# A change to a kernel

A Trainium2 kernel in raw Bass. Each change is traced through the code before it is run; then its result is given, and at the end why.

## The inputs

From the reference program:

~~~python
D_MODEL = 1024
BATCH = 1
SEQ = 512
DEPTH = 1
GRID_W = 64
CTX_LEN = 256
N_MIX_GROUPS = 4
D_GROUP = D_MODEL // N_MIX_GROUPS
D_MIX = N_MIX_GROUPS * D_GROUP
A_HEADS = 4
A_QK = 32
A_V = D_GROUP // A_HEADS
Q_BLOCK = 128
ROPE_BASE = 10000.0
B_HEADS = 4
B_DIM = D_GROUP // B_HEADS
WIN_R = 8
WIN_C = 16
POOL_SIZES = (2, 4, 8, 16)
POOL_CH = D_GROUP // len(POOL_SIZES)
HY_CH = D_GROUP
HY_ORDER = 2
HY_SHORT = 3
HY_BANDS = 16
HY_EMB = 1 + 2 * HY_BANDS
HY_HIDDEN = 64
HY_SIN_FREQ = 1.0
HY_MIN_DECAY = math.log(1e-2) / 1.5
HY_MAX_DECAY = math.log(1e-2) / 0.3
D_IN = 2 * A_HEADS * 2 * A_QK + A_HEADS * A_V + 3 * B_HEADS * B_DIM + D_GROUP + (HY_ORDER + 1) * HY_CH
N_EXPERTS = 16
N_EXPERT_GROUPS = 4
TOPK_GROUPS = 1
TOP_K = 2
D_EXPERT = 512
EPS = 1e-6
F32 = jnp.float32
DEPTH_2 = 2
N_META = 16
BLOCK = 128
META_PAD = BLOCK - N_META
RMS_EPS = 1e-6
NEG_INF = -1e30
LRU_WIDTH = D_MODEL // 2
LRU_HEADS = 8
LRU_BLOCK_W = LRU_WIDTH // LRU_HEADS
CONV_W = 4
LRU_C = 8.0
def setup_inputs(seed=0):
    out = dict(first_inputs(seed))
    for name, value in second_inputs(seed + 1).items():
        if name != "x":
            out[name + "_2"] = value
    return out
def setup_inputs(seed=0):
    import zlib
    import numpy as np
    out = dict(_drawn_inputs(seed))
    spreads = {}
    factors = {'a_lambda': 8.0,
     'b_rpb': 8.0,
     'mix_norm_ab_2': 3.708,
     'lru_b_a_2': 44.077,
     'lru_b_i_2': 32.54,
     'q_norm_2': 8.0,
     'k_norm_2': 8.0,
     'attn_sinks_2': 200.0,
     'mix_norm_ret_2': 75.863,
     'lru_conv_b_2': 4.927,
     'ffn_norm_2': 8.0}
    for name, (base, spread) in spreads.items():
        noise = np.random.default_rng([zlib.crc32(name.encode()), seed]).standard_normal(out[name].shape)
        drawn = base * np.exp(spread * noise) if base else spread * noise
        out[name] = jnp.asarray(drawn.astype(out[name].dtype))
    for name, factor in factors.items():
        out[name] = (out[name] * factor).astype(out[name].dtype)
    return out
~~~

## The kernel

This version passes the check below. Parts that the changes do not touch are left out, as marked.

~~~python
import math
from contextlib import ExitStack
import concourse.bass as bass
from concourse import mybir
ALU = mybir.AluOpType
ACT = mybir.ActivationFunctionType
AX_X = mybir.AxisListType.X
F32 = mybir.dt.float32
U32 = mybir.dt.uint32
I32 = mybir.dt.int32
P = 128
D = 1024
KT = D // P
S = 512
C = 256
META = 16
T2 = META + S
HALF2 = T2 // 2
NKEY = C + S
ST = S // P
NKT = NKEY // P
GRID = 64
WIN_R, WIN_C = 8, 16
HEADS = 4
DH = 64
EXPERTS = 16
FF = 2816
FFT = FF // P
# ... lines 29 to 35 left out
HALF = S // 2
# ... lines 37 to 73 left out
    at, out = 0, {}
# ... lines 75 to 79 left out
    def __init__(self, banks, order, after, released, order_step=0, free_step=0):
        self.bank, self.banks, self.order, self.after, self.released = banks[0], banks, order, after, released
        self.order_step, self.free_step = order_step, free_step
class Banks:
# ... lines 84 to 88 left out
    def take(self, *banks):
        after = sorted({self.last[b] for b in banks if self.last[b] is not None})
        first = banks[0]
        self.releases[first] += 1
        p = Product(banks, self.order, after, self.releases[first])
        for b in banks:
            self.last[b] = (first, self.releases[first])
        self.order += 1
        return p
# ... lines 98 to 108 left out
        for bank in set(pattern):
# ... lines 110 to 134 left out
FF_PAIRS, FF_LOOPED, FF_BODY = FFT - 1, 12, 6
FF_HALF = FFT // 2
# ... lines 137 to 140 left out
def plan():
# ... lines 142 to 162 left out
    r["aq"] = b.many(1)
    r["hy_f", 1] = b.many(4)
    r["aq"] += b.many(1)
    r["hy_i", 1] = b.many(2)
# ... lines 167 to 196 stand in the diff
    r["ms_2"], = b.many(1)
    r["mod2"] += b.many(1)
# ... lines 199 to 237 left out
    for n, halves in ((0, 2), (1, 1)):
# ... lines 239 to 245 left out
        if n == 0:
# ... lines 247 to 255 left out
            heads = [[b.take(seven_banks(j)[i]) for j in range(2)] for i in (P1, P2)]
            tails = [[b.take(x) for x in seven_banks(j)[P6:]] for j in range(2)]
            r["ret_out"] = [[heads[0][j], heads[1][j], *tails[j]] for j in range(2)]
# ... lines 259 to 265 stand in the diff
AFTER_QK = [("xr", 0), ("xr", 1), ("qk_sw", 4), ("qk_sw", 0), ("xr", 2), ("qk_sw", 1), ("qk_sw", 2), ("xr", 3), ("qk_sw", 3)]
def swa_keys(t):
# ... lines 268 to 295 left out
def two_blocks(nc, d):
# ... lines 297 to 300 left out
    with ExitStack() as ctx:
        def sb(name, *shape):
            return ctx.enter_context(nc.sbuf_tensor(name, [P, *shape], F32))
        def sem(name):
            return ctx.enter_context(nc.semaphore(name))
        weights_and_work = sb("weights_and_work", RING * TILE + 23552)
        ring = weights_and_work[:, 0:RING * TILE].rearrange("p (r t) -> p r t", r=RING)
        arena = weights_and_work[:, RING * TILE:RING * TILE + 23552]
        x = sb("residual", KT, T2)
        h_flat = sb("normed", KT * NKEY)
        mix = sb("mixed", KT, T2)
# ... lines 312 to 315 left out
        ps = ctx.enter_context(nc.psum_tensor("products", [P, 8, 512], F32))
# ... lines 317 to 324 left out
        def piece(of, at, *shape):
            n = math.prod(shape)
            v = of[:, at:at + n]
            if len(shape) == 2:
                v = v.rearrange("p (a b) -> p a b", a=shape[0])
            if len(shape) == 3:
                v = v.rearrange("p (a b c) -> p a b c", a=shape[0], b=shape[1])
            if len(shape) == 4:
                v = v.rearrange("p (a b c e) -> p a b c e", a=shape[0], b=shape[1], c=shape[2])
            return v
        con_flat = const[:, :]
        ident, ones, head_ones = con("ident"), con("ones"), con("head_ones")
        eps, eps_squared = tiny[:, 0:1], tiny[:, 1:2]
# ... lines 338 to 346 left out
        neg_lam = tiny[:, 180:181]
        sub_g = tiny[:, 181:182]
        neg_max = piece(tiny, 182, 2, 4)
        row_sum = piece(tiny, 190, 2, 4)
        row_inv = piece(tiny, 198, 2, 4)
# ... lines 352 to 363 left out
        sub_ms, sub_ln, sub_rs = (tiny[:, a:a + HEADS] for a in (428, 432, 436))
# ... lines 365 to 392 left out
        bias = piece(arena, 17656, HEADS, 15, GRID)
# ... lines 394 to 396 left out
        aq = piece(arena, 0, 2, S)
        ak = piece(arena, 1024, 2, NKEY)
# ... lines 399 to 410 stand in the diff
        pool_u = piece(arena, 9216, 2, S + 16)
        pool_s = [piece(arena, 10272 + 1056 * i, 2, S + 16) for i in range(4)]
# ... lines 413 to 415 left out
        mix_flat = mix[:, :, :].rearrange("p k t -> p (k t)")
        rows = piece(mix_flat, 0, ST, D)
# ... lines 418 to 429 left out
        key = arena[:, 17568:17568 + EXPERTS]
# ... lines 431 to 444 left out
        order, first, landing_e = (arena[:, a:a + EXPERTS] for a in (15640, 15656, 15672))
# ... lines 446 to 515 left out
        bank_free = [sem(f"bank_free_{i}") for i in range(8)]
# ... lines 517 to 529 left out
        h_ready = sem("h_ready")
        mod1_ready = sem("mod1_ready")
# ... lines 532 to 540 stand in the diff
        zero_set, results_zeroed, last_set = sem("zeros_set"), sem("results_zeroed"), sem("last_job_one_hot_set")
        rows_stored, places, gather_set, result_set = (sem(n) for n in (
# ... lines 543 to 569 left out
        def bank(p, n=512):
            return ps[:, p.bank, 0:n]
        def wide(p, n):
            return ps[:, p.bank:p.bank + len(p.banks), :].rearrange("p b n -> p (b n)")[:, 0:n]
# ... lines 574 to 579 left out
        def ready(eng, p, it=None):
            eng.wait_ge(done, plus(p.order + 1, p.order_step, it))
        def read(eng, p, it=None):
            eng.wait_ge(bank_free[p.bank], plus(p.released, p.free_step, it))
        def read_last(eng, p, turns):
            eng.wait_ge(bank_free[p.bank], p.released + p.free_step * (turns - 1))
        def bcast(ap, axis, n):
            a = ap.unsqueeze(axis)
            shape = list(a.shape)
            shape[axis] = n
            return a.to_broadcast(shape)
# ... lines 591 to 599 left out
            def link(self, ins):
                ins.then_inc(self.step, 1)
                self.n += 1
                self.eng.wait_ge(self.step, plus(self.n, self.per, self.it))
# ... lines 604 to 610 left out
        def _(sp):
# ... lines 612 to 656 left out
            def first_of(e, i):
# ... lines 658 to 662 left out
                else:
                    ready(sp, r["w_out"][2 * (i - RING + 4) + 1])
# ... lines 665 to 671 stand in the diff
                for i in range(RING - 4, RING):
                    first_of(e, i)
# ... lines 674 to 792 left out
        def _(pe):
            made = [0]
            tile_no = [0]
            def fill(p, it=None):
                for b, v in p.after:
                    pe.wait_ge(bank_free[b], plus(v, p.free_step, it))
            def finish(p, ins):
                assert p.order == made[0], (p.order, made[0])
                made[0] += 1
                ins.then_inc(done, 1)
# ... lines 803 to 808 left out
            def begin(ins):
                ins.then_inc(begun, 1)
# ... lines 811 to 896 left out
            def group_sums(sq, p, n, base):
                fill(p)
                for k in range(KT):
                    pe.wait_ge(squares, base + k + 1)
                    o = 32 * (k % 4)
                    m = pe.matmul(ps[o:o + 32, p.bank, 0:n], ones[:, 0:32], sq[:, k, 0:n], start=(k < 4), stop=(k >= 4),
                                  skip_group_check=True)
# ... lines 904 to 931 left out
            def hyena():
# ... lines 933 to 937 left out
                def turned(o):
                    for part in range(2):
                        for tt in range(2):
                            p = r["hy_t", o][2 * part + tt]
                            fill(p)
                            for c in range(2):
                                pe.wait_ge(folded, 4 * o + 2 * c + part + 1)
                                at = HALF * part + tt * P
                                m = pe.transpose(ps[:, p.bank, c * P:(c + 1) * P], fold[:, c, at:at + P], ident)
                            finish(p, m)
# ... lines 948 to 959 left out
                def inverse(o):
                    for c in range(2):
                        p = r["hy_i", o][c]
                        fill(p)
                        for part in range(2):
                            for kt in range(ST):
                                if c == 0 and part == 0:
                                    pe.wait_ge(spec_ready, ST * o + kt + 1)
                                of = (part + kt // 2) % 2
# ... lines 969 to 987 left out
            def projections():
# ... lines 989 to 1003 left out
                for t in range(NKT):
                    token_major(r["v"][t], lambda k, t=t: h1[:, k, t * P:(t + 1) * P], w, P, t == NKT - 1)
# ... lines 1006 to 1011 left out
            def token_major(p, acts, w, n_tok, last, it=None):
                fill(p, it)
                for k in range(KT):
                    m = pe.matmul(ps[0:n_tok, p.bank, :], acts(k), w[k // 2][:, k % 2, :], start=(k == 0), stop=(k == KT - 1))
                    if last and k % 2 == 0:
# ... lines 1017 to 1066 stand in the diff
                    p = r["out_1", m]
                    n = out_1_at(m)
                    if k == 0:
                        pe.wait_ge(landed[n % RING], 16 * (n // RING + 1))
                        fill(p)
                    w = ring[:, n % RING, :].rearrange("p (m k c) -> p m k c", m=2, k=4)
# ... lines 1073 to 1115 stand in the diff
                pe.wait_ge(mod_read, 16)
                pe.wait_ge(mod_added, 16)
                for n, part in enumerate(parts):
                    for i in range(8):
                        m = pe.matmul(ps[:, p.bank, 8 * n + i:8 * n + i + 1], acc2[:, part, i * P:(i + 1) * P], ones[:, 0:1],
# ... lines 1121 to 1128 stand in the diff
                    p = r["w_out"][i]
                    fill(p)
                    for k in range(4):
                        m = pe.matmul(bank(p), w[:, i % 2, k], mix[:, k, 0:S], start=(k == 0), stop=(k == 3))
                        if i % 2 == 0 and k == 0:
                            begin(m)
                    finish(p, m)
            def router():
# ... lines 1137 to 1141 left out
                for k in range(KT):
                    o = 32 * (k % 4)
                    pe.wait_ge(h_ready, 2 * KT + k + 1)
                    m = pe.matmul(ps[o:o + 32, p.bank, :], router_w[:, k, :], h2[:, k, 0:S], start=(k < 4), stop=(k >= 4),
                                  skip_group_check=True)
# ... lines 1147 to 1187 left out
            def experts():
# ... lines 1189 to 1200 left out
                with pe.Fori(0, n_jobs) as it:
                    landing = pe.value_load(landing_i[0:1, bass.ds(it, 1)], min_val=16, max_val=16 * EXPERTS)
                    pe.wait_ge(job_turned, it * 2 + 2)
                    for side in range(2):
                        for pair in range(4):
                            s = slots[4 * side + pair]
                            pe.wait_ge(e_landed[s], landing)
                            for k in (2 * pair, 2 * pair + 1):
                                at = 512 * (k % 2)
                                for b in range(2):
                                    m = pe.matmul(ps[UNIT * b:UNIT * (b + 1), side, :], job_t[:, k, UNIT * b:UNIT * (b + 1)],
                                                  expert_w[b][:, s, at:at + 512], start=(k == 0), stop=(k == KT - 1),
                                                  skip_group_check=True)
# ... lines 1214 to 1221 left out
                    for k in range(4):
# ... lines 1223 to 1226 left out
                        for half in range(2):
                            for b in range(2):
                                m = pe.matmul(ps[UNIT * b:UNIT * (b + 1), 4 + half, :], hid_t[:, k, UNIT * b:UNIT * (b + 1)],
                                              expert_w[b][:, s, half * 512:(half + 1) * 512], start=(k == 0), stop=(k == 3),
                                              skip_group_check=True)
# ... lines 1232 to 1305 left out
                def scores(i):
                    if i == len(GROUPS):
                        return
                    t, a = GROUPS[i]
                    q0, nq = swa_queries(t)
                    p = r["swa_s", i]
                    fill(p)
                    for hh in range(4):
                        j, kv = 2 * a + hh // 2, hh % 2
                        o = DH * kv
                        for col, key, n in swa_keys(t):
                            m = pe.matmul(ps[0:nq, hh, col:col + n], qk[o:o + DH, j, q0:q0 + nq], qk[o:o + DH, 4, key:key + n],
                                          start=True, stop=True)
                    finish(p, m)
# ... lines 1320 to 1534 left out
                def first(g):
                    w.append([k8(weights("ret_out", at[g] + i)) for i in range(4)])
                    return product(r["ret_out"][g][P1], 8, n, lambda k: w[g][0][:, k], lambda k: ret_y[:, k, 0:n], fresh=True)
                def second(g):
                    product(r["ret_out"][g][P2], 8, n, lambda k: w[g][1][:, k], lambda k: ret_y[:, 8 + k, 0:n], fresh=True)
# ... lines 1540 to 1584 left out
        def _(act):
# ... lines 1586 to 1598 left out
            def copy(p, out, src, scale=1.0, it=None):
                ready(act, p, it)
                act.activation(out, src, ACT.Copy, scale=scale).then_inc(bank_free[p.bank], 1)
            def filters():
# ... lines 1603 to 1612 left out
                for tt in range(ST):
                    read(act, r["f_h3"][2 * tt])
                    read(act, r["f_h3"][2 * tt + 1])
                    act.activation(f_sq[:, tt], filt[:, tt], ACT.Square).then_inc(filter_sq, 1)
# ... lines 1617 to 1620 left out
            def modulation():
# ... lines 1622 to 1624 left out
                act.activation(rstd[:, 0:S], bank(p), ACT.Ln, bias=eps, scale=1.0 / 32).then_inc(bank_free[p.bank], 1)
                q = r["f_norm"]
                ready(act, q)
                act.activation(conv_rs, ps[:, q.bank, 0:4], ACT.Ln, bias=eps, scale=1.0 / 32).then_inc(bank_free[q.bank], 1)
                read(act, p)
                act.activation(rstd[:, 0:S], rstd[:, 0:S], ACT.Exp, scale=-0.5).then_inc(rstd_ready, 1)
                read(act, q)
                act.activation(conv_rs, conv_rs, ACT.Exp, scale=-0.5).then_inc(filter_rs, 1)
# ... lines 1633 to 1637 left out
            def hyena():
# ... lines 1639 to 1642 left out
                def turned(o):
                    for tt, p in enumerate(r["hy_t", o]):
                        copy(p, sig_t[:, tt // 2, tt % 2], bank(p, 256))
# ... lines 1646 to 1655 left out
                act.activation(rstd[:, T2:T2 + C], bank(p, C), ACT.Ln, bias=eps, scale=1.0 / 32).then_inc(bank_free[p.bank], 1)
                read(act, p)
                act.activation(rstd[:, T2:T2 + C], rstd[:, T2:T2 + C], ACT.Exp, scale=-0.5).then_inc(rstd_ready, 1)
# ... lines 1659 to 1661 left out
                for k in range(KT):
                    act.wait_ge(scaled, KT + k + 1)
                    act.activation(h1[:, k, 0:C], h1[:, k, 0:C], ACT.Identity, bias=mod1[:, k, 1:2]).then_inc(h_ready, 1)
# ... lines 1665 to 1680 left out
            def attentions():
                act.wait_ge(lam_arg, 1)
                act.activation(lam_t[:, 66:68], lam_t[:, 64:66], ACT.Exp).then_inc(lam_exp, 1)
                def exps(s, kind):
                    if s == len(STEPS):
                        return
                    p = r["scores", s, kind]
                    act.wait_ge(max_a if kind == "A" else max_b, s + 1)
                    for c in range(2 if kind == "A" else 1):
                        i = c if kind == "A" else 2
                        to, of = (prob_a[:, c], wide(p, 2 * NKEY)[:, c * NKEY:(c + 1) * NKEY]) if kind == "A" else (prob_b, wide(p, NKEY))
                        ins = act.activation(to, of, ACT.Exp, bias=neg_max[:, s % 2, i:i + 1], accum_out=row_sum[:, s % 2, i:i + 1])
                    ins.then_inc(bank_free[p.bank], 1)
                def turned(s, kind):
# ... lines 1695 to 1733 stand in the diff
                for k in range(KT):
                    act.wait_ge(scaled, 2 * KT + k + 1)
                    act.activation(h2[:, k, 0:S], h2[:, k, 0:S], ACT.Identity, bias=mod2[:, 8 + k:9 + k]).then_inc(h_ready, 1)
                copy(r["router"], logit_parts, bank(r["router"]))
                for i, p in enumerate(r["rows"]):
                    if i == 1:
                        read(act, r["logits"])
                        act.activation(rt[1], rt[0], ACT.Exp).then_inc(route_exp, 1)
                    copy(p, rows[:, i // 2, (i % 2) * 512:(i % 2 + 1) * 512], bank(p))
                act.activation(meta_sq, x[:, :, 0:META], ACT.Square, scale=D ** -0.5).then_inc(meta_squared, 1)
                act.wait_ge(gain_sq_set, 1)
                act.activation(gain_root, gain_sq, ACT.Ln, scale=1.0 / D).then_inc(gain_logs, 1)
                root([r["ms_meta"]], [(T2, META)], rstd)
                act.wait_ge(gain_logs, 1)
                act.activation(gain_root, gain_root, ACT.Exp, scale=0.5).then_inc(gain_roots, 1)
            def experts():
                act.wait_ge(jobs_ready, 1)
                n_jobs = act.value_load(n_jobs_i[0:1, 0:1], min_val=MIN_JOBS, max_val=MAX_JOBS)
                def turned(at, it):
                    for h in range(2):
                        act.wait_ge(rows_turned, plus(at + h, 2, it))
                        act.activation(job_t[:, 4 * h:4 * h + 4], ps[:, 2 + h, :].rearrange("p (k t) -> p k t", k=4), ACT.Copy)\
                           .then_inc(job_turned, 1)
                turned(1, None)
                with act.Fori(0, n_jobs) as it:
# ... lines 1759 to 1763 left out
                    for h in range(2):
                        act.activation(job_out[:, h], ps[:, 4 + h, :], ACT.Copy, scale=gate_t[:, bass.ds(it, 1)]).then_inc(y_ready, 1)
            def ab_in():
                act.wait_ge(gain_roots, 1)
                for k in range(KT):
                    read(act, r["moe_out"][k])
                    act.activation(mix[:, k, 0:S], x[:, k, META:T2], ACT.Square, scale=gain_root[:, k:k + 1]).then_inc(squares, 1)
# ... lines 1771 to 1773 left out
                act.activation(rstd[:, 0:S], bank(p), ACT.Ln, bias=eps_squared, scale=1.0 / 32).then_inc(bank_free[p.bank], 1)
                read(act, p)
                act.activation(rstd[:, 0:S], rstd[:, 0:S], ACT.Exp, scale=-0.5).then_inc(rstd_ready, 1)
                squares_of(x[:, :, META:T2], mix, S)
                for i in QK_ORDER:
                    copy_halves(r["qk"][i], qk[:, i])
                    read(act, r["qk"][i])
                    act.activation(qk_sq[:, i], qk[:, i], ACT.Square, scale=DH ** -0.5).then_inc(qk_sqr, 1)
# ... lines 1782 to 1786 left out
                for i in QK_ORDER:
                    p = r["qk_ms"][i]
                    ready(act, p)
                    act.activation(halves_of(qk_rs[:, i]), both_halves(p), ACT.Ln, bias=eps).then_inc(bank_free[p.bank], 1)
                for i in QK_ORDER:
                    read(act, r["qk_ms"][i])
                    act.activation(qk_rs[:, i], qk_rs[:, i], ACT.Exp, scale=-0.5).then_inc(rstd_ready, 1)
                act.wait_ge(lru_y, 1)
                act.activation(lru_t[:, 4:8], lru_t[:, 0:4], ACT.Exp, scale=-1.0).then_inc(lru_e, 1)
# ... lines 1796 to 1807 left out
            def lru_gains():
                act.wait_ge(lru_cr, 1)
                for i in range(4):
                    read(act, r["lru"][i, 0])
                    act.activation(g_a[:, i], g_r[:, i], ACT.Exp, scale=lru_c[:, i:i + 1]).then_inc(lru_act, 1)
# ... lines 1813 to 1823 left out
            def swa():
                swa_exps(0)
                for i, (t, a) in enumerate(GROUPS):
                    nq = swa_queries(t)[1]
                    n = len(swa_chunks(t))
                    for hh, p in enumerate(r["swa_t", i]):
                        ready(act, p)
                        to = prob2_t[:, hh, :].rearrange("p (c q) -> p c q", c=3)
                        of = ps[:, p.bank, 0:384].rearrange("p (c q) -> p c q", c=3)
# ... lines 1833 to 1979 left out
        def _(dve):
# ... lines 1981 to 2074 left out
            def hyena():
# ... lines 2076 to 2112 left out
                def gated(o):
                    for c, p in enumerate(r["hy_i", o]):
# ... lines 2115 to 2123 left out
                        else:
                            tt_(mix[:, 6 + c, 0:HALF], sig[:, 0:HALF], by[:, 0:HALF], ALU.mult)
                            tt_(mix[:, 6 + c, S - 1:HALF - 1:-1], sig[:, HALF:S], by[:, HALF:S], ALU.mult).then_inc(mixed, 1)
# ... lines 2127 to 2135 left out
                for k in range(KT):
                    stt(h1[:, k, 0:C], h1[:, k, 0:C], gain1[:, k, 1:2], rstd[:, T2:T2 + C], ALU.mult, ALU.mult).then_inc(scaled, 1)
                filtered(1)
                gated(1)
            def fold_of(of, c):
                tt_(fold[:, c, 0:HALF], of[:, 0:HALF], of[:, HALF:S], ALU.add).then_inc(folded, 1)
                tt_(fold[:, c, HALF:S], of[:, 0:HALF], of[:, HALF:S], ALU.subtract).then_inc(folded, 1)
            def projections():
# ... lines 2144 to 2184 left out
                link(ts(sub_g, par("subln_g"), 1.0 - LAM_INIT, None, ALU.mult))
                for i, p in enumerate(r["pool_w"]):
                    ready(dve, p)
                    ts(mix[:, 4 + i, 0:S], bank(p), par("pool_scale")[:, i:i + 1], None, ALU.mult).then_inc(bank_free[p.bank], 1)
            def attentions():
                def maxima(s, kind):
                    if s == len(STEPS):
                        return
                    t, h = STEPS[s]
                    p = r["scores", s, kind]
                    ready(dve, p)
                    if kind == "A":
                        dve.tensor_reduce(neg_max[:, s % 2, 0:2], wide(p, 2 * NKEY).rearrange("p (c k) -> p c k", c=2), AX_X, ALU.max,
# ... lines 2198 to 2221 stand in the diff
                link(tt_(neg_lam, lam_t[:, 67:68], lam_t[:, 66:67], ALU.subtract))
                link(ts(neg_lam, neg_lam, -LAM_INIT, None, ALU.add))
                maxima(0, "B")
                def take_out(m):
                    p = r["out_1", m]
                    ready(dve, p)
# ... lines 2228 to 2246 stand in the diff
                ready(dve, p)
                for n, part in enumerate(parts):
# ... lines 2249 to 2252 left out
            def first_out():
                modulation_2(0, (0,))
                for i, p in enumerate(r["w_out"]):
# ... lines 2256 to 2258 left out
                    link(stt(xi, part_out[i], mod2[:, i:i + 1], xi, ALU.mult, ALU.add))
                    ready(dve, p)
                    stt(xi, bank(p), mod2[:, i:i + 1], xi, ALU.mult, ALU.add).then_inc(bank_free[p.bank], 1)
# ... lines 2262 to 2264 left out
            def router():
# ... lines 2266 to 2288 left out
                tt_(shifted, lg, bcast(col[0], 2, EXPERTS), ALU.subtract).then_inc(bank_free[p.bank], 1)
# ... lines 2290 to 2338 left out
                HALF = EXPERTS // 2
                for b in range(2):
                    of = slice(b * HALF, (b + 1) * HALF)
# ... lines 2342 to 2514 left out
                def maxima(i):
                    t, a = GROUPS[i]
                    nq, (col, _, n) = swa_queries(t)[1], swa_keys(t)[-1]
                    mc, mw = SWA_MASKS.get(t, (0, col + n))
                    p = r["swa_s", i]
                    ready(dve, p)
                    s = ps[0:nq, 0:4, 0:col + n]
                    link(tt_(s, s, bcast(swa_mask[0:nq, mc:mc + mw], 1, 4), ALU.add))
                    nm = neg_max[0:nq, i % 2]
                    link(dve.tensor_reduce(nm, s, AX_X, ALU.max, negate=True))
                    link(tt_(nm, nm, neg_sink[0:nq, 4 * a:4 * a + 4], ALU.min))
                    tt_(sink_d[0:nq, i % 2], nm, neg_sink[0:nq, 4 * a:4 * a + 4], ALU.subtract).then_inc(swa_max, 1)
# ... lines 2527 to 2821 left out
                def sums(g, i):
                    at = START["ret_out"] + 4 * g
                    a11, a12, a21, a22 = (ring[:, (at + j) % RING] for j in range(4))
                    s1, s2, s3, s4 = (out_sums[g % 2][:, j] for j in range(4))
                    if i == 0:
                        for j in range(at, at + 4):
                            dve.wait_ge(landed[j % RING], 16 * (j // RING + 1))
                        tt_(s1, a21, a22, ALU.add).then_inc(out_tiles, 1)
                    if i == 1:
                        dve.wait_ge(out_tiles, 4 * g + 1)
                        tt_(s2, s1, a11, ALU.subtract).then_inc(out_tiles, 1)
                    if i == 2:
                        tt_(s3, a11, a21, ALU.subtract).then_inc(out_tiles, 1)
                    if i == 3:
                        dve.wait_ge(out_tiles, 4 * g + 2)
                        tt_(s4, a12, s2, ALU.subtract).then_inc(out_tiles, 1)
# ... lines 2838 to 2895 left out
def shape_constants():
# ... lines 2897 to 2900 left out
    head_ones = np.kron(np.eye(2), np.ones((DH, DH)))
# ... lines 2902 to 2910 left out
    inv = 10000.0 ** (-np.arange(8, dtype=f) / 8)
# ... lines 2912 to 2918 left out
    inv = 500000.0 ** (-np.arange(8, dtype=f) / 8)
# ... lines 2920 to 2922 left out
    inv = 10000.0 ** (-np.arange(P, dtype=f) / P)
# ... lines 2924 to 2951 left out
    inv = []
    for w in (2, 4, 8, 16):
        inv.append(1.0 / (np.clip(t + w // 2, 0, S) - np.clip(t - w // 2, 0, S)))
    inv = np.repeat(np.stack(inv), DH, 0).reshape(2, P, S).transpose(1, 0, 2)
    out["pool_inv"] = inv
    return {k: np.ascontiguousarray(v, dtype=np.float32) for k, v in out.items()}
def lay_out(x, c, ctx, c_ctx, norm1_g, norm2_g, ada_w, ada_b, w_in, w_out, a_lambda, a_subln_g, b_rpb,
# ... lines 2959 to 2994 left out
    w_in0, w_out0, ada0 = (np.asarray(w)[0] for w in (w_in, w_out, ada_w))
# ... lines 2996 to 3017 left out
    gates = np.stack(gates, 1).reshape(1, P, TILE)
    ab_o = np.asarray(ab_w_out_2)[0]
    ab_o = tiles(np.concatenate([ab_o[:512], ab_o[512:][q_cols]], 0))
    ffn = []
    for n in range(2):
        gu, dn = np.asarray(ffn_w_gu_2)[n], np.asarray(ffn_w_down_2)[n]
        ffn.append(np.concatenate([alternate(tiles(gu[:, :FF]), tiles(gu[:, FF:])), down(dn)]))
    ret = np.asarray(ret_w_in_2)[0]
    heads = []
    for h in range(RET_HEADS):
        heads += [moving(ret[:, 2048 + h * 512:2560 + h * 512]), tiles(ret[:, h * 256:h * 256 + 256]),
# ... lines 3029 to 3034 stand in the diff
    parts = {"mod1_a": ada1[:11], "dft_a": k["dft"][:1], "mod1_b": ada1[11:], "dft_b": k["dft"][1:], "hyena": hy[[4, 5, 0, 1, 2, 3]], "mixers": mixers, "values": values,
             "mod2": mod2, "w_out": out_2, "ab_qk": ab_tiles[[8 + i for i in QK_ORDER]], "ab_values": ab_v,
             "ab_x": ab_tiles[0:4], "lru_gates": gates, "ab_gate": ab_tiles[4:8], "ab_out": ab_o, "ffn0": ffn[0], "ret": np.concatenate(heads), "ret_out": ro,
# ... lines 3038 to 3040 left out
    weights = np.concatenate([parts[name] for name, _ in STREAM], 0)
    small = {
        "c": np.stack([rows(np.asarray(c)[0]), rows(c_ctx)], 2), "norm1_g": rows(norm1_g), "norm2_g": rows(norm2_g),
        "final_g": rows(final_g), "norm_ab": rows(mix_norm_ab_2), "norm_ret": rows(mix_norm_ret_2),
        "norm_ffn": rows(ffn_norm_2), "ada_b": rows(ada_b), "a_lambda": every(a_lambda),
        "subln_g": np.tile(np.asarray(a_subln_g).reshape(DH, 1), (2, 1)), "pool_scale": rows(pool_scale),
# ... lines 3047 to 3060 left out
    wide = np.pad(rpb, ((0, 0), (1, 1), (GRID - WIN_C, GRID - WIN_C)))
# ... lines 3062 to 3064 left out
    bias = np.concatenate([picked[:, :, 1:16], picked[:, :, 0:15]], 0)
# ... lines 3066 to 3070 left out
    def feature_major(v):
        v = np.asarray(v)
        return v.reshape(-1, KT, P).transpose(2, 1, 0)
# ... lines 3074 to 3094 left out
~~~

## The check

Each version is built for the chip and then run in the instruction-level simulator with its race detector on. The run must end, and the outputs must be finite and agree with the reference within bounds. A version can fail by a data race, a semaphore race, a deadlock, NaN or inf, wrong values, a read of memory that it has not written, or a refusal by the build. The simulator fills memory that was never written with NaN and refuses most reads of bytes that still belong to an earlier tile.

## Change 1, to the kernel above

~~~diff
--- before.py
+++ after.py
@@ -167,30 +167,24 @@
     for name, n in (("ak", 4), ("rope", 4), ("bq", 2), ("bk", 4), ("pool", 2), ("v", NKT),
                     ("pool_w", 2)):
         r[name] = b.many(n)
-    def scores(s, kind):
+    def scores(s):
         if s < len(STEPS):
-            r["scores", s, kind] = b.take(0, 1, 2) if kind == "A" else b.take(3, 4)
-    def turned(s, kind):
-        r["T", s, kind] = [b.take(5), b.take(6)]
-    def weighed(s, kind):
-        if s >= 0:
-            r["PV", s, kind] = b.take(6)
-    scores(0, "A")
-    scores(0, "B")
+            r["scores", s, "B"] = b.take(3, 4)
+            r["scores", s, "A"] = b.take(0, 1, 2)
+    scores(0)
     for s in range(len(STEPS)):
-        scores(s + 1, "A")
-        turned(s, "A")
-        weighed(s - 1, "B")
-        scores(s + 1, "B")
-        turned(s, "B")
+        scores(s + 1)
+        if s > 0:
+            r["PV", s - 1] = b.take(6)
+        for kind in "AB":
+            r["T", s, kind] = [b.take(5), b.take(6)]
         if s % 2 == 1:
             r["out_1", s // 2] = b.take(7)
-        weighed(s, "A")
-        if s in OUT_AT:
-            r["OT", OUT_AT[s]] = [b.take(5), b.take(6)]
-    weighed(len(STEPS) - 1, "B")
+        if s in SUMMED_AT:
+            r["o_sum", SUMMED_AT[s]] = b.take(5)
+    r["PV", len(STEPS) - 1] = b.take(6)
     r["mod2"] = [b.take(0)]
-    r["OT", ST - 1] = [b.take(5), b.take(6)]
+    r["o_sum", ST - 1] = b.take(5)
     b.turn = 1
     r["w_out"] = b.many(8)
     r["mod2"] += b.many(1)
@@ -259,7 +253,7 @@
             r["ret_out"] += [[b.take(x) for x in seven_banks(j)] for j in range(2)]
     return r
 STEPS = [(t, h) for t in range(ST) for h in range(HEADS)]
-OUT_AT = {HEADS * t + 5: t for t in range(ST - 1)}
+SUMMED_AT = {HEADS * t + 4: t for t in range(ST - 1)}
 GROUPS = [(t, a) for t in range(5) for a in range(2)]
 HALVES2 = [(0, HALF2), (HALF2, HALF2)]
 QK_ORDER = [4, 0, 1, 2, 3]
@@ -399,12 +393,13 @@
         bq = piece(arena, 2560, 2, S)
         bk = piece(arena, 3584, 2, NKEY)
         vals = piece(arena, 5120, NKT, 2, 256)
-        o_tok = piece(arena, 8192, 2, 2, 256)
-        prob_a = piece(arena, 9216, 2, NKEY)
-        prob_b = arena[:, 10752:10752 + NKEY]
-        prob_t = piece(arena, 12288, 2, NKT, P)
+        prob_a = piece(arena, 8192, 2, NKEY)
+        joined_a = arena[:, 9728:9728 + NKEY]
+        prob_b = arena[:, 10496:10496 + NKEY]
+        scaled_b = arena[:, 11264:11264 + NKEY]
+        prob_t = piece(arena, 12032, 2, NKT, P)
+        o_root = arena[0:DH, 13568:13568 + HEADS * P]
         raw_a = piece(mix[:, :, :].rearrange("p k t -> p (k t)"), 0, 4, S)
-        o_sq = arena[:, 13824:13824 + 256]
         part_out = [arena[:, a:a + S] for a in [14080 + S * m for m in range(6)] + [21496, 21496 + S]]
         acc2 = piece(h_flat, 2 * D, 4, TILE)
         mod_term = h_flat[:, 0:D]
@@ -532,9 +527,10 @@
         conv_ready, spec_ready, folded = sem("conv_ready"), sem("spectrum_ready"), sem("signal_folded")
         roped, pooled = sem("roped"), sem("pooled")
         half_scored = sem("bank_of_both_score_halves_written")
-        max_a, max_b, prob_ready, inv_b = sem("max_a"), sem("max_b"), sem("prob_ready"), sem("row_inverse_b")
+        max_a, max_b, prob_ready, b_ready = sem("max_a"), sem("max_b"), sem("prob_ready"), sem("prob_b_ready")
+        prob_scaled = sem("prob_a_scaled")
         bias_set, lam_arg, lam_exp = sem("bias_set"), sem("lam_arg"), sem("lam_exp")
-        sub_sum, sub_logs, sub_root, sub_done = (sem(n) for n in ("o_a_squares", "o_a_logs", "o_a_roots", "o_a_normed"))
+        sub_squared, sub_root, sub_done = (sem(n) for n in ("o_a_squares", "o_a_roots", "o_a_normed"))
         mixed = sem("mixed_ready")
         route_exp, chosen, jobs_ready = (sem(n) for n in ("router_exp", "experts_chosen", "jobs_ready"))
         passed = sem("waits_passed")
@@ -665,7 +661,7 @@
                 sp.dma_start(expert_w[e][:, slots[i], :], d["experts"][e, i]).then_inc(e_landed[slots[i]], 16)
             for i in range(RING - 4):
                 first_of(0, i)
-            ready(sp, r["OT", ST - 1][1])
+            ready(sp, r["PV", len(STEPS) - 1])
             for i in range(RING - 4):
                 first_of(1, i)
             for e in range(2):
@@ -1017,50 +1013,50 @@
                         begin(m)
                 finish(p, m)
             def attentions():
-                def scores(s, kind):
+                def scores(s):
                     if s == len(STEPS):
                         return
                     t, h = STEPS[s]
-                    p = r["scores", s, kind]
+                    a, b_ = r["scores", s, "A"], r["scores", s, "B"]
                     o = 64 * (h % 2)
-                    fill(p)
-                    if kind == "A":
-                        for c, at, key, width in ((0, 0, 0, 512), (1, NKEY, 0, 256), (1, 1024, 256, 512), (0, 512, 512, 256)):
-                            rows_ = slice(o + 32 * c, o + 32 * c + 32)
-                            if at == 512:
-                                pe.wait_ge(half_scored, s + 1)
-                            m = pe.matmul(wide(p, 2 * NKEY)[:, at:at + width], aq[rows_, h // 2, t * P:(t + 1) * P],
-                                          ak[rows_, h // 2, key:key + width], start=True, stop=True)
-                            if s == 0 and at == 0:
-                                begin(m)
-                            if at == NKEY:
-                                m.then_inc(half_scored, 1)
-                    else:
-                        for at, width in ((0, 512), (512, 256)):
-                            m = pe.matmul(wide(p, NKEY)[:, at:at + width], bq[o:o + DH, h // 2, t * P:(t + 1) * P],
-                                          bk[o:o + DH, h // 2, at:at + width], start=True, stop=True)
-                    finish(p, m)
+                    fill(b_)
+                    fill(a)
+                    def first(c, at, key, width):
+                        rows_ = slice(o + 32 * c, o + 32 * c + 32)
+                        return pe.matmul(wide(a, 2 * NKEY)[:, at:at + width], aq[rows_, h // 2, t * P:(t + 1) * P],
+                                         ak[rows_, h // 2, key:key + width], start=True, stop=True)
+                    def second(at, width):
+                        rows_ = slice(DH - o, 2 * DH - o)
+                        return pe.matmul(wide(b_, NKEY)[:, at:at + width], bq[rows_, h // 2, t * P:(t + 1) * P],
+                                         bk[rows_, h // 2, at:at + width], start=True, stop=True)
+                    m = first(0, 0, 0, 512)
+                    if s == 0:
+                        begin(m)
+                    second(0, 512)
+                    first(1, 1024, 256, 512)
+                    first(0, 512, 512, 256).then_inc(half_scored, 1)
+                    finish(b_, second(512, 256))
+                    pe.wait_ge(half_scored, s + 1)
+                    finish(a, first(1, NKEY, 0, 256))
                 def turn(s, kind):
-                    of = prob_a[:, 0] if kind == "A" else prob_b
-                    if kind == "A":
-                        pe.wait_ge(prob_ready, s + 1)
-                    else:
-                        read(pe, r["scores", s, "B"])
+                    pe.wait_ge(prob_ready if kind == "A" else b_ready, s + 1)
+                    of = joined_a if kind == "A" else scaled_b
                     for j, p in enumerate(r["T", s, kind]):
                         fill(p)
                         for kt in range(4 * j, min(4 * j + 4, NKT)):
                             m = pe.transpose(ps[:, p.bank, (kt % 4) * P:(kt % 4 + 1) * P], of[:, kt * P:(kt + 1) * P], ident)
                         finish(p, m)
-                def weigh(s, kind):
+                def weigh(s):
                     t, h = STEPS[s]
-                    a = "AB".index(kind)
-                    p = r["PV", s, kind]
+                    p = r["PV", s]
                     fill(p)
                     for kt in range(NKT):
                         if kt % 4 == 0:
-                            read(pe, r["T", s, kind][kt // 4])
-                        m = pe.matmul(ps[:, p.bank, 0:DH], prob_t[:, a, kt, :], vals[:, kt, a, h * DH:(h + 1) * DH],
-                                      start=(kt == 0), stop=(kt == NKT - 1))
+                            for kind in "AB":
+                                read(pe, r["T", s, kind][kt // 4])
+                        for a, head in ((0, h), (1, h ^ 1)):
+                            m = pe.matmul(ps[DH * a:DH * (a + 1), p.bank, 0:P], vals[:, kt, a, head * DH:(head + 1) * DH], prob_t[:, a, kt, :],
+                                          start=(kt == 0), stop=(kt == NKT - 1), skip_group_check=True)
                     finish(p, m)
                 def out_1(s, i):
                     m, k = s // 2, 2 * (s % 2) + i
@@ -1073,43 +1069,37 @@
                     ins = pe.matmul(bank(p), w[:, m % 2, k], mix[:, 4 + k, 0:S], start=(k == 0), stop=(k == 3))
                     if k == 3:
                         finish(p, ins)
-                def feature_major(t):
-                    pe.wait_ge(sub_done, t + 1)
-                    read(pe, r["PV", HEADS * t + 3, "B"])
-                    for a, p in enumerate(r["OT", t]):
-                        fill(p)
-                        for c in range(2):
-                            m = pe.transpose(ps[:, p.bank, c * P:(c + 1) * P], o_tok[:, t % 2, a, c * P:(c + 1) * P], ident)
-                        finish(p, m)
+                def summed(t):
+                    p = r["o_sum", t]
+                    fill(p)
+                    pe.wait_ge(sub_squared, t + 1)
+                    finish(p, pe.matmul(ps[0:DH, p.bank, :], head_ones[0:DH, 0:DH], o_root, start=True, stop=True))
                 pe.wait_ge(roped, 4)
                 for j in (1, 3):
                     read(pe, r["ak"][j])
-                scores(0, "A")
                 read(pe, r["bq"][1])
                 for j in range(4):
                     read(pe, r["bk"][j])
-                scores(0, "B")
+                scores(0)
                 for j in range(NKT):
                     read(pe, r["v"][j])
                 pe.wait_ge(mixed, MIXED_1)
                 for p in r["pool_w"]:
                     read(pe, p)
                 for s in range(len(STEPS)):
-                    scores(s + 1, "A")
+                    scores(s + 1)
+                    if s > 0:
+                        weigh(s - 1)
                     turn(s, "A")
                     out_1(s, 0)
-                    if s > 0:
-                        weigh(s - 1, "B")
-                    scores(s + 1, "B")
                     turn(s, "B")
                     out_1(s, 1)
-                    weigh(s, "A")
-                    if s in OUT_AT:
-                        feature_major(OUT_AT[s])
-                weigh(len(STEPS) - 1, "B")
+                    if s in SUMMED_AT:
+                        summed(SUMMED_AT[s])
+                weigh(len(STEPS) - 1)
                 modulation_2(0, (0,))
                 tile_no[0] += 36
-                feature_major(ST - 1)
+                summed(ST - 1)
             def modulation_2(j, parts):
                 p = r["mod2"][j]
                 fill(p)
@@ -1121,8 +1111,8 @@
                                       start=True, stop=True)
                 finish(p, m)
             def first_out():
-                for p in r["OT", ST - 1]:
-                    read(pe, p)
+                read(pe, r["PV", len(STEPS) - 1])
+                pe.wait_ge(sub_done, ST)
                 for i in range(8):
                     if i % 2 == 0:
                         w = weights("w_out", i // 2).rearrange("p (m k c) -> p m k c", m=2, k=4)
@@ -1695,39 +1685,38 @@
                     for j, p in enumerate(r["T", s, kind]):
                         n = 4 if j == 0 else 2
                         copy(p, prob_t[:, "AB".index(kind), 4 * j:4 * j + n], bank(p, n * P).rearrange("p (k q) -> p k q", k=n))
-                def weighed(s, kind):
+                def weighed(s):
                     t, h = STEPS[s]
-                    if kind == "B":
-                        act.wait_ge(inv_b, s + 1)
-                    p = r["PV", s, kind]
-                    copy(p, o_tok[:, t % 2, "AB".index(kind), h * DH:(h + 1) * DH], bank(p, DH),
-                         row_inv[:, s % 2, 0:1] if kind == "A" else row_inv[:, s % 2, 2:3])
+                    p = r["PV", s]
+                    copy(p, mix[:, h, t * P:(t + 1) * P], bank(p, P))
+                def squares_a(t):
+                    if t > 0:
+                        act.wait_ge(sub_done, t)
+                    read(act, r["PV", HEADS * t + 3])
+                    act.activation(o_root.rearrange("p (h q) -> p h q", h=HEADS), mix[0:DH, 0:HEADS, t * P:(t + 1) * P], ACT.Square)\
+                       .then_inc(sub_squared, 1)
                 def roots(t):
-                    act.wait_ge(sub_sum, t + 1)
-                    act.activation(sub_ln, sub_ms, ACT.Ln, bias=eps, scale=1.0 / DH).then_inc(sub_logs, 1)
-                    act.wait_ge(sub_logs, t + 1)
-                    act.activation(sub_rs, sub_ln, ACT.Exp, scale=-0.5).then_inc(sub_root, 1)
-                def feature_major(t):
-                    for a, p in enumerate(r["OT", t]):
-                        copy(p, mix[:, 2 * a:2 * a + 2, t * P:(t + 1) * P], bank(p, 2 * P).rearrange("p (c q) -> p c q", c=2),
-                             sub_g if a == 0 else 1.0)
+                    p = r["o_sum", t]
+                    ready(act, p)
+                    act.activation(o_root, ps[0:DH, p.bank, :], ACT.Ln, bias=eps[0:DH], scale=1.0 / DH).then_inc(bank_free[p.bank], 1)
+                    read(act, p)
+                    act.activation(o_root, o_root, ACT.Exp, scale=-0.5).then_inc(sub_root, 1)
                 exps(0, "A")
                 exps(0, "B")
                 for s in range(len(STEPS)):
-                    turned(s, "A")
                     exps(s + 1, "A")
                     if s > 0:
-                        weighed(s - 1, "B")
+                        weighed(s - 1)
+                    turned(s, "A")
+                    if s in SUMMED_AT:
+                        squares_a(SUMMED_AT[s])
+                    exps(s + 1, "B")
                     turned(s, "B")
-                    exps(s + 1, "B")
-                    weighed(s, "A")
-                    if s % HEADS == 0 and s > 0:
-                        roots(s // HEADS - 1)
-                    if s in OUT_AT:
-                        feature_major(OUT_AT[s])
-                weighed(len(STEPS) - 1, "B")
+                    if s - 1 in SUMMED_AT:
+                        roots(SUMMED_AT[s - 1])
+                weighed(len(STEPS) - 1)
+                squares_a(ST - 1)
                 roots(ST - 1)
-                feature_major(ST - 1)
             def router():
                 squares_of(x[:, :, META:T2], sq_2, S, lambda k: read(act, r["w_out"][k]))
                 root([r["ms_2"]], [(0, S)], rstd)
@@ -2198,24 +2187,29 @@
                                           negate=True).then_inc(max_a, 1)
                     else:
                         sc = wide(p, NKEY)
-                        b = bias[:, h, 7 - 2 * t:15 - 2 * t, :].rearrange("p a b -> p (a b)")
+                        b = bias[:, h ^ 1, 7 - 2 * t:15 - 2 * t, :].rearrange("p a b -> p (a b)")
                         link(tt_(sc[:, C:NKEY], sc[:, C:NKEY], b, ALU.add))
                         dve.tensor_reduce(neg_max[:, s % 2, 2:3], sc, AX_X, ALU.max, negate=True).then_inc(max_b, 1)
                 def joined(s):
                     read(dve, r["scores", s, "A"])
                     sums, inv = row_sum[:, s % 2], row_inv[:, s % 2]
                     link(dve.reciprocal(inv[:, 0:2], sums[:, 0:2]))
-                    link(stt(inv[:, 1:2], inv[:, 1:2], neg_lam, sums[:, 0:1], ALU.mult, ALU.mult))
-                    stt(prob_a[:, 0], prob_a[:, 1], inv[:, 1:2], prob_a[:, 0], ALU.mult, ALU.add).then_inc(prob_ready, 1)
-                def head_squares(t):
-                    read(dve, r["PV", HEADS * t + 3, "A"])
-                    of = o_tok[:, t % 2, 0]
-                    link(tt_(o_sq, of, of, ALU.mult))
-                    dve.tensor_reduce(sub_ms, o_sq.rearrange("p (h c) -> p h c", h=HEADS), AX_X, ALU.add).then_inc(sub_sum, 1)
+                    link(ts(inv[:, 1:2], inv[:, 1:2], neg_lam, None, ALU.mult))
+                    if s > 0:
+                        ready(dve, r["T", s - 1, "A"][1])
+                    ts(joined_a, prob_a[:, 0], inv[:, 0:1], None, ALU.mult).then_inc(prob_scaled, 1)
+                    dve.wait_ge(prob_scaled, s + 1)
+                    stt(joined_a, prob_a[:, 1], inv[:, 1:2], joined_a, ALU.mult, ALU.add).then_inc(prob_ready, 1)
+                def scaled_by_sum(s):
+                    read(dve, r["scores", s, "B"])
+                    link(dve.reciprocal(row_inv[:, s % 2, 2:3], row_sum[:, s % 2, 2:3]))
+                    if s > 0:
+                        ready(dve, r["T", s - 1, "B"][1])
+                    ts(scaled_b, prob_b, row_inv[:, s % 2, 2:3], None, ALU.mult).then_inc(b_ready, 1)
                 def head_norm(t):
                     dve.wait_ge(sub_root, t + 1)
-                    of = o_tok[:, t % 2, 0].rearrange("p (h c) -> p h c", h=HEADS)
-                    tt_(of, of, bcast(sub_rs, 2, DH), ALU.mult).then_inc(sub_done, 1)
+                    of = mix[0:DH, 0:HEADS, t * P:(t + 1) * P]
+                    stt(of, of, sub_g[0:DH], o_root.rearrange("p (h q) -> p h q", h=HEADS), ALU.mult, ALU.mult).then_inc(sub_done, 1)
                 maxima(0, "A")
                 dve.memset(zeros, 0.0).then_inc(zero_set, 1)
                 dve.wait_ge(lam_exp, 1)
@@ -2228,19 +2222,15 @@
                     dve.tensor_copy(part_out[m], bank(p)).then_inc(bank_free[p.bank], 1)
                 for s in range(len(STEPS)):
                     joined(s)
+                    scaled_by_sum(s)
+                    maxima(s + 1, "A")
+                    maxima(s + 1, "B")
                     if s % 2 == 0 and s > 0:
                         take_out(s // 2 - 1)
-                    if s in OUT_AT:
-                        head_norm(OUT_AT[s])
-                    maxima(s + 1, "A")
-                    if s % HEADS == 0 and s > 0:
-                        head_squares(s // HEADS - 1)
+                    if s - 2 in SUMMED_AT:
+                        head_norm(SUMMED_AT[s - 2])
                     mod2_term(2 * s)
-                    read(dve, r["scores", s, "B"])
-                    dve.reciprocal(row_inv[:, s % 2, 2:3], row_sum[:, s % 2, 2:3]).then_inc(inv_b, 1)
-                    maxima(s + 1, "B")
                 take_out(7)
-                head_squares(ST - 1)
                 head_norm(ST - 1)
             def modulation_2(j, parts):
                 p = r["mod2"][j]
@@ -3029,6 +3019,8 @@
                   tiles(ret[:, 1024 + h * 256:1280 + h * 256]), tiles(ret[:, 4096 + h * 512:4608 + h * 512])]
     ro = np.asarray(ret_w_out_2)[0]
     ro = tiles(ro).reshape(KT, P, 2, TILE).transpose(0, 2, 1, 3).reshape(16, P, TILE)
+    a_rows, b_rows = w_out0[0:256].reshape(HEADS, DH, D), w_out0[256:512].reshape(HEADS, DH, D)[[1, 0, 3, 2]]
+    w_out0 = np.concatenate([np.stack([a_rows, b_rows], 1).reshape(512, D), w_out0[512:]], 0)
     out_2, out_1 = (tiles(w_out0)[:, :, a:a + 512].reshape(4, 2, P, 512).transpose(0, 2, 1, 3).reshape(4, P, TILE) for a in (0, 512))
     mod2 = np.stack([ada[16 + 8 * mod2_tile(j)[0] + mod2_tile(j)[1]] for j in range(32)]).reshape(4, 8, P, TILE)
     mod2 = np.concatenate([out_1[:, None], mod2], 1).reshape(36, P, TILE)
~~~

### Trace

**Step 1. The diff, hunk by hunk.**
- `plan`: B scores (banks 3, 4) are taken before A (0, 1, 2); one `PV` per step (bank 6); `T` A and B (banks 5, 6); `o_sum` (bank 5) replaces `OT`.
- `SUMMED_AT = {4: 0, 8: 1, 12: 2}` replaces `OUT_AT`.
- Arena: `prob_a`, `joined_a`, `prob_b`, `scaled_b`, `prob_t`, `o_root` are placed; `o_tok`, `o_sq` go.
- Semaphores: `b_ready`, `prob_scaled`, `sub_squared` arrive; `inv_b`, `sub_sum`, `sub_logs` go.
- SP waits on the last `PV` instead of the last `OT`.
- PE: interleaved scores, `turn` from the scaled buffers, `weigh` with two column tiles, `summed`, new order; `first_out` waits `sub_done`.
- ACT: `weighed` writes `mix`; `squares_a`, `roots`; new order.
- DVE: bias index `h ^ 1`, `joined`, `scaled_by_sum`, `head_norm`; new order.
- `lay_out`: rows of `w_out0` permuted.

**Step 2. Arena ranges.** `vals` ends at 5120 + 6·2·256 = 8192. Then `prob_a` 8192–9728, `joined_a` –10496, `prob_b` –11264, `scaled_b` –12032, `prob_t` –13568, `o_root` –14080, and `part_out[0]` starts at 14080. Nothing overlaps. Earlier pool buffers lie under some of these; DVE's `ready(dve, p)` on `pool_w` precedes `maxima(0, "A")`, and `exps(0, "A")` waits on `max_a`, so the pool products come first. Other earlier users of 8192–9216 are in lines left out.

**Step 3. Scores on PE.** Does bank 1 meet two row tiles at once? `first(0, 512, 512, 256)` writes bank 1, columns 0–255, from rows o..o+31 and increments `half_scored`; `pe.wait_ge(half_scored, s + 1)` precedes `first(1, NKEY, 0, 256)`, bank 1, columns 256–511. The Trainium skill's PSUM page says different row tiles may not access one bank at the same time; the wait separates them. The other matmuls go to banks 0, 2, 3 and 4. `finish(b_)` precedes `finish(a)`, as B is taken first, so the order assertion holds. At h = 0 the B rows are 64–127, which is head 1, and at h = 1 they are 0–63, head 0; `bias[:, h ^ 1]`, `head = h ^ 1` and the permutation `[1, 0, 3, 2]` of B's output rows agree.

**Step 4. Probability buffers.** Can `exps(s + 1, "A")` overwrite `prob_a` while `joined(s)` reads it? It waits `max_a` ≥ s + 2, and that reduction is issued on DVE after the `stt` of `joined(s)`; VectorE's queue is strict FIFO as the skill's PSUM page states it, and the increment comes from the later instruction. `prob_b` is covered the same way by `max_b`. `joined_a` is rewritten after `ready(dve, r["T", s - 1, "A"][1])`, and its in-place second operation follows a wait on `prob_scaled`. `scaled_b` has its own wait on `T` B. `prob_t` is rewritten by `turned(s, ...)` after `weighed(s - 1)`, whose `copy` waits for the last matmul that read it.

**Step 5. `weigh`.** Column tiles write partitions 0–63 and 64–127 of bank 6, disjoint quadrants, so each `start` clears only its own quadrants. Each trip waits for both kinds of `T` copies before reading `prob_t`. The output is 64 features by 128 queries per tile, and `weighed` copies all 128 partitions into `mix[:, h, t*P:(t+1)*P]`.

**Step 6. First trips of the ordering.** At s = 0, PE does `scores(1)`, which needs `exps(0, B)` and `exps(0, A)`, both issued on ACT before the loop. DVE's `joined(0)` and `scaled_by_sum(0)` need the same two. ACT's `exps(1, "A")` needs `maxima(1, "A")`, which follows them. PE's `turn(0, "A")` needs `prob_ready` 1, and the bank 5 and 6 copies then come from ACT's `turned(0, "A")`. PE's `turn(0, "B")` needs those copies; ACT reaches `turned(0, "B")` after `exps(1, "B")`. The trip closes.

**Step 7. s = 4.** PE: `scores(5)`, `weigh(3)`, `turn(4, A)`, `turn(4, B)`, then `summed(0)`. ACT: `exps(5, A)`, `weighed(3)`, `turned(4, A)`, `squares_a(0)` (increments `sub_squared` to 1), `exps(5, B)`, `turned(4, B)`. `summed(0)` fills bank 5 after the copy of `T(4, B)[0]`, and its `sub_squared` wait is met, so the product finishes. ACT's test `s - 1 in SUMMED_AT` is false at s = 4 (3 is not a key). Bank 5 therefore holds `o_sum[0]`, not yet released.

**Step 8. s = 5.** Who needs bank 5 next? In `plan`, after `r["o_sum", 0] = b.take(5)`, trip 5 takes `r["T", 5, "A"] = [b.take(5), b.take(6)]`. `take` sets `after` from `self.last[b]`, which is now the release of `o_sum[0]`. Call its count R. On PE, `turn(5, "A")` runs `fill(p)` before its first transpose: `pe.wait_ge(bank_free[5], R)`.

The one increment that brings `bank_free[5]` to R is in ACT's `roots(0)`: `.then_inc(bank_free[p.bank], 1)` on the `Ln`. ACT calls it at the end of trip 5, under `if s - 1 in SUMMED_AT`, with s − 1 = 4.

Before that call, ACT trip 5 issues `exps(6, "A")`, `weighed(4)`, then `turned(5, "A")`. The latter's `copy` does `ready(act, p)` on `T(5, A)[0]`, waiting for `done` ≥ its order + 1. That count comes from PE's `finish(p, m)` after the blocked `fill`.

So PE waits in `turn(5, "A")` for ACT's `roots(0)`, and ACT waits in `turned(5, "A")` for PE's `turn(5, "A")`.

**Step 9. Could something break that cycle?** An earlier bank 5 release would have to be extra; each earlier product on bank 5, every `T(s, kind)[0]`, is released once by `copy`, which gives R − 1. ACT executes its stream in order, so `roots(0)` cannot pass the wait in front of it. DVE has no part in the pair: `joined(5)` can set `prob_ready` 6, yet PE still stands at `fill`. No timing alters this.

**Step 10. Remaining places.** `head_norm(0)` on DVE at s = 6 waits `sub_root` 1, which never comes. The end-of-loop `summed(3)` and `roots(3)` have no later `T`, so that order alone would have closed. SP's new wait precedes the last use of `o_root`; the placement of `expert_w[1]` is in lines left out. New operands (`eps[0:DH]`, `sub_g[0:DH]`, `head_ones[0:DH, 0:DH]`) are partition slices starting at 0, with matching outputs.

**Step 11. Weighing.** Nothing in trips 0–4 shows a failure. The wait cycle of Step 8 is met at the sixth step on every schedule: bank 5 is held by `o_sum[0]`, and its release is queued behind a copy whose source product needs that bank. The forecast is a deadlock between PE and ACT at s = 5, with later concerns never reached.

Verdict before the run: it deadlocks (chance of passing: 3 in 100).

### Result

The version deadlocked.

~~~text
DeadlockException: Deadlock detected!
simulate(): machine quiescent with 39 timeline(s) still parked — deadlock:
  core 0 I-169: parked on SemWait { wait: SyncWait { sync_type: semaphore, id: 116, ant_name: Some("products_done"), wait_mode: sem_ge_imm, wait_value: Some(140), wait_reg: None }, receive_overhead_ns: 0 }
  core 0 I-2059: parked on SemWait { wait: SyncWait { sync_type: semaphore, id: 122, ant_name: Some("bank_free_5"), wait_mode: sem_ge_imm, wait_value: Some(20), wait_reg: None }, receive_overhead_ns: 29 }
  core 0 I-7131: parked on SemWait { wait: SyncWait { sync_type: semaphore, id: 116, ant_name: Some("products_done"), wait_mode: sem_ge_imm, wait_value: Some(121), wait_reg: None }, receive_overhead_ns: 8 }
[cut]
~~~

## Trying a fix

Step 8 found this fault. `bank_free_5` at 20 fits PE's `fill` before `turn(5, "A")`; `products_done` at 121 fits ACT's `ready` for that product, queued ahead of `roots(0)`. A repair must release `o_sum` before `turned(s, "A")`; bank order in `plan` stays.

~~~diff
--- before.py
+++ after.py
@@ -1708,4 +1708,6 @@
                     if s > 0:
                         weighed(s - 1)
+                    if s - 1 in SUMMED_AT:
+                        roots(SUMMED_AT[s - 1])
                     turned(s, "A")
                     if s in SUMMED_AT:
@@ -1713,6 +1715,4 @@
                     exps(s + 1, "B")
                     turned(s, "B")
-                    if s - 1 in SUMMED_AT:
-                        roots(SUMMED_AT[s - 1])
                 weighed(len(STEPS) - 1)
                 squares_a(ST - 1)
~~~

`roots(0)` now needs only `summed(0)`, whose operand and bank come from ACT's fifth trip, so the release, which PE's next `T` requires, precedes the copy of that `T`. ACT's releases of bank 5 then follow `plan`. The same holds at steps 9 and 13, and `head_norm` still follows `sub_root`. The remaining risk is what the deadlock hid: SP's earlier wait could let `expert_w[1]` reach `o_root`, depending on left-out placement, or values could differ. A pass is likely. Chance of passing: 82 in 100.

The patched version passed the check.

The run confirms that the wait cycle is gone and that no second fault failed the check; the patched version was not run on a chip. The patch cures the fault, and gives up `roots` running behind `turned(s, "B")`. Moving only `roots`'s `ready` and its `Ln` would also release the bank, since the `Ln` carries the increment (not run). The forecast's "needs only `summed(0)`" holds for the wait inside `roots(0)` but leaves out ACT's order: `exps(6, "A")` and `weighed(4)` still precede it. PE issues the products these two need, in `scores(6)` and `weigh(4)`, ahead of `turn(5, "A")`, so they do not bring the cycle back. The `expert_w[1]` worry guessed at left-out lines.

## Why change 1 failed

The deciding rule comes from the code: an engine that runs its stream in order must release a bank before it waits for that bank's next product. Before the change, `feature_major(OUT_AT[s])` copied `OT` out at the end of the same ACT trip, ahead of the next step's transposes. A chip would likely hang too: the Trainium skill's page on debugging hangs lists unsatisfiable semaphore waits as a cause (not run).

The trace in hindsight. The trace's forecast was right, by the right cause. Step 8 decided it, and Step 9 adds that no timing alters it.

Step 10 is imprecise at one point: "`head_norm(0)` on DVE at s = 6 waits `sub_root` 1". The wait is in the code, but DVE does not get that far. `joined(6)` comes first in that trip, and its `ready(dve, r["T", s - 1, "A"][1])` needs the second transpose product of step 5, which PE has not made.

Step 9 has a false detail: it says that each earlier product on bank 5 is a `T(s, kind)[0]` released by `copy`. Steps 0 to 4 give ten of those and `o_sum[0]` is one more, so nine of the 20 releases in the message belong to products before the attentions. Its conclusion that no release is extra still stands.

The deadlock left open the left-out lines named in Steps 2 and 10. The patched version leaves those placements unchanged and passes, so they did not fail the check.

To carry over. When a change adds a product to a rotating PSUM bank, find the bank's next user in the plan and check that the engine releasing the new product does so before its own wait for that next user, or for anything that depends on that user.
